# A change to a kernel

A Trainium2 kernel in raw Bass. Each change is traced through the code before it is run; then its result is given, and at the end why.

## The inputs

From the reference program:

~~~python
D_MODEL = 2048
BATCH = 1
SEQ = 256
DEPTH = 1
BRANCH_W = D_MODEL // 2
N_BRANCHES = 3
CONV_A_WIDTH = 31
ATT_PATTERNS = ((128, 1), (512, 4), (2048, 16))
ATT_GROUPS = len(ATT_PATTERNS)
ATT_HEADS = 8
ATT_HEAD_DIM = BRANCH_W // ATT_HEADS
ATT_W = ATT_GROUPS * ATT_HEADS * ATT_HEAD_DIM
ATT_BLOCK = 128
CONV_C_WIDTH = 3
OFF_Q = 2 * BRANCH_W
OFF_K = OFF_Q + ATT_W
OFF_V = OFF_K + ATT_W
OFF_C = OFF_V + ATT_W
OFF_G = OFF_C + 3 * BRANCH_W
N_IN = OFF_G + N_BRANCHES * D_MODEL
MOE_EXPERTS = 64
MOE_TOPK = 8
MOE_GROUPS = 8
MOE_TOPK_GROUPS = 4
MOE_FFN = D_MODEL // 8
MOE_SHARED_FFN = MOE_FFN
MOE_ROUTED_SCALE = 2.5
MOE_BLOCK = 128
LN_EPS = 1e-5
NEG_INF = -1e30
kernel_name = "hybrid_gated_conformer_dilated_shortconv_moe"
_drawn_inputs = setup_inputs
def setup_inputs(seed: int = 0) -> dict:
    key = jax.random.key(seed)
    ks = jax.random.split(key, 21)
    L, D, F = DEPTH, D_MODEL, MOE_FFN
    beta = (8.0 * DEPTH) ** -0.25
    def nrm(k, shape, scale):
        return jax.random.normal(k, shape, jnp.float32) * scale
    return {
        "x": nrm(ks[0], (BATCH, SEQ, D), 1.0),
        "w_in": nrm(ks[1], (L, D, N_IN), D ** -0.5),
        "conv_a_w": nrm(ks[2], (L, CONV_A_WIDTH, BRANCH_W), CONV_A_WIDTH ** -0.5),
        "conv_a_b": nrm(ks[3], (L, BRANCH_W), 0.01),
        "ln_a_g": 1.0 + nrm(ks[4], (L, BRANCH_W), 0.01),
        "ln_a_b": nrm(ks[5], (L, BRANCH_W), 0.01),
        "conv_c_w": nrm(ks[6], (L, CONV_C_WIDTH, BRANCH_W), CONV_C_WIDTH ** -0.5),
        "w_branch": nrm(ks[7], (L, N_BRANCHES, BRANCH_W, D), BRANCH_W ** -0.5),
        "w_out": nrm(ks[8], (L, D, D), D ** -0.5 * beta),
        "ln1_g": 1.0 + nrm(ks[9], (L, D), 0.01),
        "ln1_b": nrm(ks[10], (L, D), 0.01),
        "router_w": nrm(ks[11], (L, D, MOE_EXPERTS), D ** -0.5),
        "router_bias": nrm(ks[12], (L, MOE_EXPERTS), 0.01),
        "w_gate": nrm(ks[13], (L, MOE_EXPERTS, D, F), D ** -0.5),
        "w_up": nrm(ks[14], (L, MOE_EXPERTS, D, F), D ** -0.5),
        "w_down": nrm(ks[15], (L, MOE_EXPERTS, F, D), F ** -0.5 * beta),
        "ws_gate": nrm(ks[16], (L, D, MOE_SHARED_FFN), D ** -0.5),
        "ws_up": nrm(ks[17], (L, D, MOE_SHARED_FFN), D ** -0.5),
        "ws_down": nrm(ks[18], (L, MOE_SHARED_FFN, D), MOE_SHARED_FFN ** -0.5 * beta),
        "ln2_g": 1.0 + nrm(ks[19], (L, D), 0.01),
        "ln2_b": nrm(ks[20], (L, D), 0.01),
    }
def setup_inputs(seed=0):
    import zlib
    import numpy as np
    out = dict(_drawn_inputs(seed))
    spreads = {}
    factors = {'conv_a_b': 3.419, 'ln_a_g': 4.488, 'ln_a_b': 10.77, 'ln2_g': 33.893, 'ln2_b': 33.377}
    for name, (base, spread) in spreads.items():
        noise = np.random.default_rng([zlib.crc32(name.encode()), seed]).standard_normal(out[name].shape)
        drawn = base * np.exp(spread * noise) if base else spread * noise
        out[name] = __import__('jax').numpy.asarray(drawn.astype(out[name].dtype))
    for name, factor in factors.items():
        out[name] = (out[name] * factor).astype(out[name].dtype)
    return out
~~~

## The kernel

This version passes the check below. Parts that the changes do not touch are left out, as marked.

~~~python
from contextlib import ExitStack
import concourse.bass as bass
from concourse import mybir
P = 128
F32 = mybir.dt.float32
F32R = mybir.dt.float32r
I32 = mybir.dt.int32
U32 = mybir.dt.uint32
ACT = mybir.ActivationFunctionType
ALU = mybir.AluOpType
AX_X = mybir.AxisListType.X
KB = 1024
# ... lines 13 to 25 left out
KNOWN = 4
WIDE = 96
NARROW = 32
RING = 6
# ... lines 30 to 32 left out
        self.ring = j % 4
        self.bank = j % 2
# ... lines 35 to 40 left out
def build(nc, x, w_in, conv_a_w, conv_a_b, ln_a_g, ln_a_b, conv_c_w, w_branch, w_out, ln1_g, ln1_b,
          router_w, router_bias, w_gate, w_up, w_down, ws_gate, ws_up, ws_down, ln2_g, ln2_b, out):
    DEPTH, D, N_IN = w_in.shape
    assert DEPTH == 1
    TOK = x.shape[1]
    TT = TOK // P
    KT = D // P
# ... lines 48 to 56 left out
    E = w_gate.shape[1]
    F = w_gate.shape[3]
    FT = F // P
    QUADS = E // 4 - 1
# ... lines 61 to 69 left out
    with ctx:
        base0 = -(-nc.sbuf_base // 32) * 32
        def at(name, shape, dt, kb):
            return nc.alloc_sbuf_tensor_at(name, shape, dt, offset=base0 + int(kb * KB))
# ... lines 74 to 104 left out
        ident = at("ident", [P, P], F32, 206.25)
# ... lines 106 to 132 left out
        ring = [at(f"ring{r}", [P, 2, 2048], F32, 16 * r) for r in range(RING)]
        h_hi = at("h_hi", [P, TT, D], F32R, 96)
        h_lo = at("h_lo", [P, TT, D], F32R, 112)
        h_turn = at("h_turn", [P, TT, D], F32, 176)
# ... lines 137 to 143 stand in the diff
        order_tie = at("order_tie", [P, E], F32, 198.5)
# ... lines 145 to 152 left out
        xt = at("xt", [P, KT, TOK], F32, 160)
# ... lines 154 to 165 left out
        extra = at("extra", [P, E], F32, 195.75)
# ... lines 167 to 189 left out
        before = at("before", [P, P], F32, 205.75)
        ps_proj = [nc.alloc_psum_tensor(f"ps_proj{r}", [P, 512], F32) for r in range(2)]
        ps_s = [nc.alloc_psum_tensor(f"ps_s{r}", [P, 1024], F32) for r in range(2)]
        ps_t = nc.alloc_psum_tensor("ps_t", [P, 1024], F32)
# ... lines 194 to 199 left out
        swing = [ps_t[:, 0:512], ps_t[:, 512:1024]]
# ... lines 201 to 205 left out
        out_banks = [gate_banks[0], gate_banks[1], proj_banks[1], proj_banks[0]]
        shared_bank = [ps_proj[0][:, :], ps_proj[1][:, :], swing[1], swing[0]] + y_bank
        tok_bank = swing[:1] + y_bank[2:] + swing[1:] + y_bank
        last_bank = swing + [ps_proj[0][:, :], ps_proj[1][:, :]]
        first_banks = [swing[(t if t < 4 else t + 1) % 2] for t in range(8)]
        quad_banks = [swing[1], ps_proj[0][:, :]] * 4
        rows_banks = [swing[1], ps_proj[1][:, :]] * 4
        job_banks = swing * 4
        x2 = x[0]
# ... lines 215 to 221 left out
        sh_gate_v = ws_gate.rearrange("e (p t) f -> e p (t f)", p=P)
        sh_up_v = ws_up.rearrange("e (p t) f -> e p (t f)", p=P)
        sh_down_v = ws_down.rearrange("e (t p) c -> e p t c", p=P)
        s_x = [sem(f"s_x{tt}") for tt in range(TT)]
        s_par, s_const, s_residue, s_turned, s_xhi, s_xlo = map(sem, (
# ... lines 227 to 229 left out
        s_hi, s_lo, s_mm = map(sem, ("s_hi", "s_lo", "s_mm"))
# ... lines 231 to 241 left out
        s_hturn, s_tokact, s_tokdve, s_hhi, s_hlo, s_rw, s_logit, s_score, s_chosen, s_count, s_counted, s_tab, s_bias = map(
            sem, ("s_hturn", "s_tokact", "s_tokdve", "s_hhi", "s_hlo", "s_rw", "s_logit", "s_score", "s_chosen", "s_count",
                  "s_counted", "s_tab", "s_bias"))
        s_tokturn, s_shgu, s_shsig, s_shhid, s_shturn, s_shht, s_shd, s_shacc = map(sem, (
            "s_tokturn", "s_shgu", "s_shsig", "s_shhid", "s_shturn", "s_shht", "s_shd", "s_shacc"))
        s_w = [sem(f"s_w{r}") for r in range(RING)]
        s_jobw = [sem(f"s_jobw{r}") for r in range(RING)]
        s_first_down = [sem(f"s_first_down{j}") for j in range(2)]
        s_first_rows = sem("s_first_rows")
        s_unit, s_select, s_gathered, s_xt, s_wmm, s_slotw, s_sig, s_hidden, s_hturned, s_ht = map(sem, (
            "s_unit", "s_select", "s_gathered", "s_xt", "s_wmm", "s_slotw", "s_sig", "s_hidden", "s_hturned", "s_ht"))
        s_spread, s_spreadt, s_yhi, s_ylo, s_comb, s_acc = map(sem, (
            "s_spread", "s_spreadt", "s_yhi", "s_ylo", "s_comb", "s_acc"))
        s_ln2p, s_done, s_turned_par, s_par_t, s_jobs, s_jobsel = map(sem, (
            "s_ln2p", "s_done", "s_turned_par", "s_par_t", "s_jobs", "s_jobsel"))
        s_stats, s_eps, s_rowchunk, s_yhic, s_yloc, s_mean, s_square, s_root, s_again, s_jobdone = map(sem, (
# ... lines 258 to 263 stand in the diff
        def seg(name, n, length, base, sums_before):
            return {"name": name, "n": n, "len": length, "base": base, "sums": sums_before,
                    "unroll": name in BY_TOKEN + ("aval", "cc")}
        segs, units, sums_units = [], 0, 0
# ... lines 268 to 318 left out
        def stream(eng, per_unit, evacuate, after, evicts_first=()):
# ... lines 320 to 346 left out
        LAST_OUT = KT // 4 - 1
        PAIRS = 2 * QUADS
# ... lines 349 to 372 stand in the diff
            shared_down()
# ... lines 374 to 381 left out
        def is_light(q):
            return isinstance(q, int) and q == 1
# ... lines 384 to 387 left out
        def selected(q):
            return 4 * q if isinstance(q, int) and q < 3 else 4 * q + 2
# ... lines 390 to 421 left out
        def _(sp):
# ... lines 423 to 430 left out
            for s in segs:
                def body(i, s=s):
                    for c in range(s["len"] // 2):
                        u = unit_of(s, i, 2 * c)
                        if is_first_unit(u):
                            whole = raw[u.raw][:, :].rearrange("p (t c) -> p t c", t=KT)
                            for h, landed in enumerate((s_raw_first, s_raw[u.raw])):
                                part = slice(h * (KT // 2), (h + 1) * (KT // 2))
                                sp.dma_start(whole[:, part, :], chunk(s["name"], i, c)[:, part, :]).then_inc(landed, 16)
                            continue
                        if not u.first:
                            sp.wait_ge(s_lo, u.n - 2)
                        if by_token(s["name"]):
                            dst = raw[u.raw][:, :].rearrange("p (t c) -> p t c", t=CT)
                        else:
                            dst = raw[u.raw][:, :].rearrange("p (t c) -> p t c", t=KT)
                        sp.dma_start(dst, chunk(s["name"], i, c)).then_inc(s_raw[u.raw], 16)
                body(0)
                if s["name"] == "qk0":
# ... lines 450 to 473 stand in the diff
                else:
                    experts = [sp.value_load(expert_at[0:1, bass.ds(first_place(q) + m, 1)], min_val=0, max_val=E - 1)
                               for m in range(8 if is_light(q) else 4)]
# ... lines 477 to 517 stand in the diff
            n_jobs = job_count(sp)
            for_more_jobs(sp, n_jobs, load_job)
            for tt in range(TT):
                for half in range(2):
                    cols = slice(half * (D // 2), (half + 1) * (D // 2))
                    sp.wait_ge(s_out[tt], half + 1)
                    sp.dma_start(out2[tt * P:(tt + 1) * P, cols], acc[:, tt, cols]).then_inc(s_done, 16)
            sp.wait_ge(s_done, 16 * 4)
        @block.gpsimd
        def _(pool):
            pool.memset(ident[:, :], 0.0).then_inc(s_pool, 1)
# ... lines 529 to 591 left out
        def _(act):
# ... lines 593 to 716 left out
            def turn_rows(tt):
                act.wait_ge(s_shifted[tt], 1)
                nc.scalar.activation(h_turn[:, tt, :].rearrange("p (t q) -> p t q", t=KT),
                                     acc[:, tt, :].rearrange("p (q t) -> p t q", t=KT), ACT.Copy).then_inc(s_hturn, 1)
# ... lines 721 to 742 left out
            def take_gathered(q, first, banks):
                for t in range(first, first + 4):
                    act.wait_ge(s_gathered, 8 * q + t + 1)
# ... lines 746 to 752 stand in the diff
                    act.wait_ge(s_hidden, p)
                nc.scalar.activation(gate_sig[:, :], ps_proj[k][:, 0:F], ACT.Silu).then_inc(s_sig, 1)
            def take_hidden(p):
                act.wait_ge(s_hturned, p + 1)
                nc.scalar.activation(ht[:, :, :], swing[0][:, 0:F].rearrange("p (f c) -> p f c", f=FT),
                                     ACT.Copy).then_inc(s_ht, 1)
            def take_spread(n):
                act.wait_ge(s_spread, n + 1)
                nc.scalar.activation(spread_t[:, :, :], swing[int(is_first(n))].rearrange("p (k c) -> p k c", k=2),
                                     ACT.Copy).then_inc(s_spreadt, 1)
            def take_rows(p, y, extra):
# ... lines 764 to 783 stand in the diff
            def quad(q, extra):
                silu(2 * q, 0, extra)
                if is_first(q):
                    take_spread(q)
                take_hidden(2 * q)
# ... lines 789 to 794 stand in the diff
                    return
                take_gathered(q + 1, 0, quad_banks)
                take_hidden(2 * q + 1)
                take_gathered(q + 1, 4, quad_banks)
# ... lines 799 to 801 left out
            def job_spread(i, bank):
                act.wait_ge(s_spread, QUADS + i + 1)
                nc.scalar.activation(spread_t[:, 0, :], bank[:, 0:TOK], ACT.Copy).then_inc(s_spreadt, 1)
            for c in range(4):
# ... lines 806 to 812 stand in the diff
                    act.wait_ge(s_gathered, job_tokens(i) + t + 1)
                    nc.scalar.activation(xt[:, 4 * t:4 * t + 4, 0:2 * SLOTS], swing[t % 2].rearrange("p (a c) -> p a c", a=4),
                                         ACT.Copy).then_inc(s_xt, 1)
# ... lines 816 to 822 stand in the diff
# ... lines 823 to 832 left out
        def _(dve):
# ... lines 834 to 1127 left out
            def places_of_experts():
                dve.wait_ge(s_counted, 1)
                dve.wait_ge(s_table, 8)
                step(nc.vector.scalar_tensor_tensor(out=order_key[:, :], in0=count_of[:, :], scalar=float(E),
                                                    in1=order_tie[:, :], op0=ALU.mult, op1=ALU.add))
                batch((nc.vector.tensor_tensor(compared[:, :], order_key[0:E, :], ident[0:E, 0:E], ALU.mult),
                       nc.vector.tensor_tensor(counted_by[:, :], count_of[0:E, :], ident[0:E, 0:E], ALU.mult)))
                batch((nc.vector.tensor_reduce(key_col, compared[:, :], AX_X, ALU.add),
                       nc.vector.tensor_reduce(count_col, counted_by[:, :], AX_X, ALU.add)))
                step(nc.vector.tensor_scalar(compared[:, :], order_key[0:E, :], key_col, None, ALU.is_gt))
                nc.vector.tensor_scalar(count_rows[:, :], ones[0:E, :], count_col, None, ALU.mult).then_inc(s_order, 1)
                step(nc.vector.tensor_reduce(rank_col, compared[:, :], AX_X, ALU.add))
                nc.vector.tensor_scalar(place_of[:, :], rank_at[0:E, :], rank_col, None, ALU.is_equal).then_inc(s_order, 1)
            def take_tables():
                dve.wait_ge(s_turntab, 1)
                nc.vector.tensor_copy(turned_tables[:, :, :], ps_proj[1][0:E, :].rearrange("p (a c) -> p a c", c=P)
                                      ).then_inc(s_order, 1)
# ... lines 1145 to 1208 left out
            def weights_of_slots(q, bank):
                dve.wait_ge(s_wmm, q + 1)
                n = 8 if is_light(q) else 4
                for k in range(2):
                    if is_light(q):
                        parts = [(begin, end, 4 * k + a) for begin, end, a in parts_of(2)]
                    elif is_mixed(q):
                        parts = [(0, WIDE, k), (WIDE, P, k + 2)]
                    else:
                        parts = [(a * SLOTS, (a + 1) * SLOTS, 2 * k + a) for a in range(2)]
                    for begin, end, column in parts:
                        halves = bank[begin:end, 2 * n * k:2 * n * (k + 1)].rearrange("p (h e) -> p e h", h=2)
                        nc.vector.tensor_reduce(slot_w[begin:end, k:k + 1], halves[:, column, :], AX_X, ALU.add
                                                ).then_inc(s_slotw, 1)
# ... lines 1223 to 1228 left out
            def take_rows(p, y):
                for half in range(2):
                    dve.wait_ge(s_yhi, 2 * p + half + 1)
                    cols = slice(half * 1024, (half + 1) * 1024)
                    nc.vector.tensor_tensor(y_lo[y][:, cols], y_half[half][:, :], y_hi[y][:, cols].bitcast(F32),
                                            ALU.subtract).then_inc(s_ylo, 1)
            def add_up(n, tt, banks):
                for c in range(4):
                    u = n + 4 * tt + c
                    dve.wait_ge(s_comb, u + 1)
                    cols = acc[:, tt, c * 512:(c + 1) * 512]
                    nc.vector.tensor_tensor(cols, banks[4 * tt + c], cols, ALU.add).then_inc(s_acc, 1)
            def select_job(i):
                dve.wait_ge(s_spread, QUADS + i)
                for a in range(2):
                    e = dve.value_load(job_expert[0:1, bass.ds(2 * i + a, 1)], min_val=0, max_val=E - 1)
                    first = dve.value_load(job_first[0:1, bass.ds(2 * i + a, 1)], min_val=0, max_val=TOK)
                    for tt in range(TT):
                        nc.vector.tensor_scalar(select[:, tt, a * SLOTS:(a + 1) * SLOTS],
                                                iota_slot[:, bass.ds(first, SLOTS)],
                                                slot_of[:, tt, bass.ds(e, 1)], None, ALU.is_equal).then_inc(s_jobsel, 1)
                    nc.vector.tensor_copy(quad_w[:, :, 0, a:a + 1], weight[:, :, bass.ds(e, 1)]).then_inc(s_jobsel, 1)
                    dve.wait_ge(s_jobsel, 8 * i + 4 * a + 3)
                    nc.vector.tensor_tensor(quad_w[:, :, 1, a:a + 1], weight[:, :, bass.ds(e, 1)],
                                            quad_w[:, :, 0, a:a + 1].bitcast(F32), ALU.subtract).then_inc(s_jobsel, 1)
# ... lines 1254 to 1273 stand in the diff
            def quad(q, extra):
# ... lines 1275 to 1278 left out
                else:
                    dve.wait_ge(s_scaled, 2)
                    if not (isinstance(q, int) and q == 1):
                        dve.wait_ge(s_acc, 8 * (q - 1))
# ... lines 1283 to 1287 left out
                    count_jobs()
# ... lines 1289 to 1296 stand in the diff
            quads(dve, quad, add_shared)
            n_jobs = job_count(dve)
            dve.wait_ge(s_acc, 8 * (QUADS - 1))
# ... lines 1300 to 1302 left out
            for c in range(4):
                dve.wait_ge(s_yhic, c + 1)
                cols = slice(c * 512, (c + 1) * 512)
                nc.vector.tensor_tensor(y_lo[0][:, cols], y_bank[c], y_hi[0][:, cols].bitcast(F32),
                                        ALU.subtract).then_inc(s_yloc, 1)
            dve.wait_ge(s_acc, 8 * QUADS)
            for tt in range(TT):
                for c in range(4):
                    n = 4 * tt + c
                    cols = acc[:, tt, c * 512:(c + 1) * 512]
# ... lines 1313 to 1315 left out
            def one_job(i):
# ... lines 1317 to 1324 left out
                for half in range(2):
                    dve.wait_ge(s_yhi, 2 * (PAIRS + i - 1) + half + 1)
                    cols = slice(half * 1024, (half + 1) * 1024)
# ... lines 1328 to 1355 left out
        def _(pe):
# ... lines 1357 to 1569 left out
            def logits(tt):
                for t in range(KT):
                    if t % 4 == 0 and tt == 0:
                        pe.wait_ge(s_tokact, t // 4 + 1)
                    elif t % 4 == 0:
                        pe.wait_ge((s_tokact, s_tokdve)[t // 4 % 2], (5, 1, 6, 2)[t // 4])
# ... lines 1576 to 1598 stand in the diff
            pe.matmul(count(0), before[:, :], chosen[:, 0, :], start=True, stop=True)
            pe.matmul(count(1), ones[:, :], chosen[:, 0, :], start=True, stop=False)
# ... lines 1601 to 1609 stand in the diff
                        pe.wait_ge(s_xt, 8 * q + t - 1)
                    for a in range(2):
                        c = (2 * t + a) * P
                        for i, (h, tt) in enumerate(((h_hi, 0), (h_hi, 1), (h_lo, 0), (h_lo, 1))):
                            ins = pe.matmul(banks[t][:, a * TOK:(a + 1) * TOK], h[:, tt, c:c + P],
                                            select[:, tt, :], start=(i == 0), stop=(i == 3))
                    ins.then_inc(s_gathered, 1)
            def slot_weights(q, bank):
                n = 8 if is_light(q) else 4
                for k in range(2):
                    for tt in range(TT):
                        ins = pe.matmul(bank[:, 2 * n * k:2 * n * (k + 1)], select[:, tt, k * P:(k + 1) * P],
                                        quad_w[:, tt, :, 0:n], start=(tt == 0), stop=(tt == TT - 1))
                ins.then_inc(s_wmm, 1)
# ... lines 1624 to 1640 stand in the diff
                for tt in range(TT):
                    ins = pe.transpose(ps_proj[1][0:E, (TT * m + tt) * P:(TT * m + tt + 1) * P], table[:, tt, :], ident[:, :])
            ins.then_inc(s_turntab, 1)
            def place_tables():
                pe.wait_ge(s_order, 3)
                for m in range(2 * TT + 2):
                    rows = turned_tables[:, m, :] if m < 2 * TT else (expert_no, count_rows)[m - 2 * TT][:, :]
# ... lines 1648 to 1654 stand in the diff
                    tt, cols = n // 4, slice(n % 4 * 512, (n % 4 + 1) * 512)
                    if n == 3:
                        pe.wait_ge(s_slotw, weighted(QUAD_SHARED))
                    elif n == 4:
# ... lines 1659 to 1681 stand in the diff
                        ins = pe.matmul(ps_proj[k][begin:end, j // 2 * F:(j // 2 + 1) * F],
                                        xt[:, j % 2 * (KT // 2) + t, 2 * k * SLOTS + begin:2 * k * SLOTS + end],
                                        w[a][:, t * F:(t + 1) * F], start=(j % 2 == 0 and t == 0),
                                        stop=(j % 2 == 1 and t == KT // 2 - 1))
                ins.then_inc(s_unit, 2 if is_light_pair(p) else 1)
            def turn_hidden(p):
                pe.wait_ge(s_hidden, p + 1)
                for f in range(FT):
                    ins = pe.transpose(swing[0][:, f * P:(f + 1) * P], hidden[:, f * P:(f + 1) * P], ident[:, :])
                ins.then_inc(s_hturned, 1)
# ... lines 1692 to 1699 left out
            def down(p, j, w, by_chunk=False, more=False):
                if j == 4:
                    pe.wait_ge(s_ht, p + 1)
                    if not is_first_pair(p):
                        pe.wait_ge(s_yhi, 2 * (p - more))
                        pe.wait_ge(s_ylo, 2 * (p - more))
                f = j - 4
                for c in range(4):
                    for begin, end, a in parts_of(p):
                        ins = pe.matmul(y_bank[c][begin:end, :], ht[:, f, begin:end],
                                        w[a][:, c * 512:(c + 1) * 512], start=(f == 0), stop=(f == FT - 1))
                    if by_chunk and j == 5 and c < 3:
                        ins.then_inc(s_rowchunk, 1)
                if not is_first_pair(p):
                    ins.then_inc(s_unit, 2 if is_light_pair(p) else 1)
                elif j == 5:
                    ins.then_inc(s_first_rows, 1)
# ... lines 1717 to 1729 left out
            def quad(q, extra):
                p = 2 * q
                pe.wait_ge(s_xt, 8 * (q + 1))
                if extra:
                    pe.wait_ge(s_shacc, 8)
# ... lines 1735 to 1741 stand in the diff
                    pe.wait_ge(s_ylo, 2 * p)
# ... lines 1743 to 1747 left out
                turn_hidden(p)
                if not is_first(q):
                    combine(8 * (q - 1), 1, both_pairs, rows_banks)
# ... lines 1751 to 1757 stand in the diff
                else:
# ... lines 1759 to 1765 stand in the diff
                    pe.wait_ge(s_ylo, 2 * p)
                    pe.wait_ge(s_hidden, p)
                    combine(8 * q, 0, [(0, 1)], quad_banks)
                    turn_hidden(p)
# ... lines 1770 to 1776 stand in the diff
                    pe.wait_ge(s_spreadt, 1)
                gather_part(q + 1, 0, 4, quad_banks)
                pe.wait_ge(s_spreadt, q + 1)
                turn_hidden(p)
                gather_part(q + 1, 4, 4, quad_banks)
# ... lines 1782 to 1788 stand in the diff
            for tt in range(TT):
                for c in range(4):
                    n = 4 * tt + c
                    pe.wait_ge(s_yloc, c + 1)
                    if n >= 4:
                        pe.wait_ge(s_acc, 8 * QUADS + n - 3)
# ... lines 1795 to 1853 left out
~~~

## The check

Each version is built for the chip and then run in the instruction-level simulator with its race detector on. The run must end, and the outputs must be finite and agree with the reference within bounds. A version can fail by a data race, a semaphore race, a deadlock, NaN or inf, wrong values, a read of memory that it has not written, or a refusal by the build. The simulator fills memory that was never written with NaN and refuses most reads of bytes that still belong to an earlier tile. The race detector takes semaphore waits and drains, with what follows from them, as order. Queue order serves between TensorE's matmuls and transposes, except in the row-tile case below; on another engine it does not order a compute instruction's write after an earlier compute instruction's read, whatever the distance. It also counts as data races, when nothing orders them, two engines on one PSUM bank and 32-partition quadrant, reads included; two matmuls from different row tiles of one tiling mode into one bank and quadrant; and two Pool instructions in which different Q7 cores both read or both write the same 16 partitions, the cores being counted from each operand's start partition. A wait on an engine's compute instruction covers its earlier compute instructions. Most reads of SBUF or PSUM bytes last written under another tensor's name are refused, padding included.

## Change 1, to the kernel above

~~~diff
--- before.py
+++ after.py
@@ -137,7 +137,8 @@
         y_hi = [at(f"y_hi{r}", [P, D], F32R, 128 + 8 * r) for r in range(2)]
         y_lo = [at(f"y_lo{r}", [P, D], F32R, 176 + 8 * r) for r in range(2)]
         sh_ht = [at(f"sh_ht{f}", [P, TOK], F32, kb) for f, kb in ((0, 192), (1, 197.5))]
-        sh_hidden = [at(f"sh_hidden{r}", [P, F], F32, 203.5 + r) for r in range(2)]
+        sh_hidden = at("sh_hidden", [P, F], F32, 195.75)
+        unit_rows = at("unit_rows", [P, P], F32R, 205.75)
         first_downs = [at("first_down0", [P, 2, 2048], F32, 128), at("first_down1", [P, 2, 2048], F32, 176)]
         rw = at("rw", [P, KT, E], F32, 198.5)
         job_table = at("job_table", [P, MAX_JOBS, E], F32, 136)
@@ -258,6 +259,7 @@
             "s_stats", "s_eps", "s_rowchunk", "s_yhic", "s_yloc", "s_mean", "s_square", "s_root", "s_again", "s_jobdone"))
         s_out = [sem(f"s_out{tt}") for tt in range(TT)]
         s_shifted = [sem(f"s_shifted{tt}") for tt in range(TT)]
+        s_unitrows, s_shgather, s_shxt = map(sem, ("s_unitrows", "s_shgather", "s_shxt"))
         s_order, s_turntab, s_placed, s_perm, s_table = map(sem, ("s_order", "s_turntab", "s_placed", "s_perm", "s_table"))
         s_pool, s_dve = map(sem, ("s_pool", "s_dve"))
         BY_TOKEN = ("v0", "v1", "gb", "out")
@@ -349,24 +351,25 @@
         QUAD_SHARED = 2
         def is_light_pair(p):
             return isinstance(p, int) and p in (2, 3)
-        def unit_number(p, j, extra):
+        def unit_number(p, j):
             if is_light_pair(p):
-                return 12 * (p - 1) + 2 * j
-            return 6 * p + j + extra + (0 if isinstance(p, int) and p < 2 else 12)
-        def unit_slot(j, extra):
-            return (j + extra) % RING
-        def unit_loads(p, j, extra):
-            return p + (j + extra) // RING + (1 if isinstance(p, int) and p < 2 else 3)
-        def light_slot(j, g):
-            return (2 * j + g) % RING
-        def light_loads(p, j, g):
-            return 2 * (p - 1) + (2 * j + g) // RING + 1
+                return 10 + 2 * j + (p - 2) * (12 + (2 if j >= 4 else 0))
+            if isinstance(p, int) and p < 2:
+                return 4 * p + j
+            return 6 * p + j + 13
+        def unit_slot(p, j):
+            return (unit_number(p, j) if isinstance(p, int) and p < 2 else j + 5) % RING
+        def unit_loads(p, j):
+            if isinstance(p, int) and p < 2:
+                return unit_number(p, j) // RING + 1
+            return p + (1 if j == 0 else 2 if j == 5 else 4)
+        def light_slot(p, j, g):
+            return ((4 + 2 * j) % RING if p == 2 else 2 * j % 4) + g
+        def light_loads(p, j):
+            return (10 + 2 * j) // RING + 1 if p == 2 else 5 + j // 2
+        SHARED_SLOTS = (4, 5)
         def is_first_pair(p):
             return isinstance(p, int) and p == 0
-        def slot_and_loads(p, j, extra):
-            if is_first_pair(p):
-                return j + 2, 1
-            return unit_slot(j, extra), unit_loads(p, j, extra)
         def quads(eng, body, shared_down):
             body(0, 0)
             body(1, 0)
@@ -450,24 +453,24 @@
                     load_parameters()
                 with sp.Fori(1, s["n"]) as i:
                     body(i)
-            for n, v in enumerate((sh_gate_v, sh_up_v)):
-                sp.wait_ge(s_lo, units - 2 + 2 * n)
-                for a in range(2):
-                    sp.dma_start(ring[n][:, a, :], v[0:1, :, a * 2048:(a + 1) * 2048].rearrange("e p m -> (e p) m")
-                                 ).then_inc(s_w[n], 16)
-            sp.wait_ge(s_mm, units)
             def pair_source(j, e):
                 if j < 4:
                     return (gate_v, up_v)[j // 2][e, :, bass.ds(j % 2 * 2048, 2048)]
                 return down_v[e, :, bass.ds(j - 4, 1), :].rearrange("e p t c -> e p (t c)")
             def load_light(p, experts):
                 for j in range(6):
+                    sp.wait_ge(s_unit, unit_number(p, j) - RING + 2 if p == 2 else 20 + 2 * j)
                     for g in range(2):
-                        sp.wait_ge(s_unit, unit_number(p, j, 0) + g - RING + 1)
-                        r = light_slot(j, g)
+                        r = light_slot(p, j, g)
                         for a in range(2):
                             sp.dma_start(ring[r][:, a, :], pair_source(j, bass.ds(experts[2 * g + a], 1)
                                                                        ).rearrange("e p m -> (e p) m")).then_inc(s_w[r], 16)
+            def load_shared_in():
+                sp.wait_ge(s_unit, unit_number(2, 4))
+                for r, v in zip(SHARED_SLOTS, (sh_gate_v, sh_up_v)):
+                    for a in range(2):
+                        sp.dma_start(ring[r][:, a, :], v[0:1, :, a * 2048:(a + 1) * 2048].rearrange("e p m -> (e p) m")
+                                     ).then_inc(s_w[r], 16)
             def load_quad(q, extra):
                 if is_first(q):
                     experts = [E - KNOWN + m for m in range(4)]
@@ -477,41 +480,44 @@
                 for k in range(2):
                     p = 2 * q + k
                     if is_light(q):
+                        if k == 1:
+                            load_shared_in()
                         load_light(p, experts[4 * k:4 * k + 4])
                         continue
                     pair = (experts[k], experts[2 + k]) if is_mixed(q) else (experts[2 * k], experts[2 * k + 1])
                     for j in range(6):
                         if is_first_pair(p) and j >= 4:
                             continue
-                        n = j + 2 if is_first_pair(p) else unit_number(p, j, extra)
-                        if not (isinstance(n, int) and n < RING):
+                        n = unit_number(p, j)
+                        if isinstance(n, int) and n < 2:
+                            sp.wait_ge(s_lo, units - 2 + 2 * n)
+                        elif isinstance(n, int) and n == 2:
+                            sp.wait_ge(s_mm, units)
+                        elif not (isinstance(n, int) and n < RING):
                             sp.wait_ge(s_unit, n - RING + 1)
-                        r = slot_and_loads(p, j, extra)[0]
+                        r = unit_slot(p, j)
                         for a in range(2):
                             sp.dma_start(ring[r][:, a, :], pair_source(j, bass.ds(pair[a], 1)).rearrange("e p m -> (e p) m")
                                          ).then_inc(s_w[r], 16)
-                        if isinstance(n, int) and n in (RING - 1, RING + 1):
-                            f = n // RING
-                            if f == 0:
-                                sp.wait_ge(s_shifted[1], 1)
-                            else:
-                                sp.wait_ge(s_hlo, 2)
-                            sp.dma_start(first_downs[f][:, :, :], pair_source(4 + f, bass.ds(E - KNOWN, 2)
-                                                                              ).rearrange("e p m -> p e m")
-                                         ).then_inc(s_first_down[f], 16)
+                        if isinstance(n, int) and n == RING - 1:
+                            for f, (moved, count) in enumerate(((s_shifted[1], 1), (s_hlo, 2))):
+                                sp.wait_ge(moved, count)
+                                sp.dma_start(first_downs[f][:, :, :], pair_source(4 + f, bass.ds(E - KNOWN, 2)
+                                                                                  ).rearrange("e p m -> p e m")
+                                             ).then_inc(s_first_down[f], 16)
                 if is_first(q):
                     sp.wait_ge(s_perm, 1)
             def load_shared_down():
-                sp.wait_ge(s_unit, unit_number(2 * QUAD_SHARED, 0, 0) - RING + 1)
+                sp.wait_ge(s_unit, unit_number(2 * QUAD_SHARED, 0) - RING)
                 for f in range(FT):
-                    sp.dma_start(ring[0][:, f, :], sh_down_v[0][:, f, :]).then_inc(s_w[0], 16)
+                    sp.dma_start(ring[4][:, f, :], sh_down_v[0][:, f, :]).then_inc(s_w[4], 16)
             quads(sp, load_quad, load_shared_down)
             def load_job(i):
                 at_place = [sp.value_load(job_expert[0:1, bass.ds(2 * i + a, 1)], min_val=0, max_val=E - 1) for a in range(2)]
                 e = [sp.value_load(expert_at[0:1, bass.ds(at_place[a], 1)], min_val=0, max_val=E - 1) for a in range(2)]
                 for j in range(6):
-                    sp.wait_ge(s_unit, unit_number(PAIRS + i, j, 1) - RING + 1)
-                    r = unit_slot(j, 1)
+                    sp.wait_ge(s_unit, unit_number(PAIRS + i, j) - RING + 1)
+                    r = unit_slot(PAIRS + i, j)
                     for a in range(2):
                         sp.dma_start(ring[r][:, a, :], pair_source(j, bass.ds(e[a], 1)).rearrange("e p m -> (e p) m")
                                      ).then_inc(s_jobw[r], 16)
@@ -746,7 +752,7 @@
                     nc.scalar.activation(xt[:, 2 * t:2 * t + 2, :].rearrange("p a c -> p (a c)"), banks[t],
                                          ACT.Copy).then_inc(s_xt, 1)
             def silu(p, k, extra):
-                act.wait_ge(s_unit, RING if is_first_pair(p) else unit_number(p, 4, extra))
+                act.wait_ge(s_unit, unit_number(p, 3) + (2 if is_light_pair(p) else 1))
                 if is_first_pair(p):
                     act.wait_ge(s_order, 2)
                 else:
@@ -764,20 +770,27 @@
                 if is_first_pair(p):
                     act.wait_ge(s_first_rows, 1)
                 else:
-                    act.wait_ge(s_unit, unit_number(p + 1, 0, extra))
+                    act.wait_ge(s_unit, unit_number(p, 5) + (2 if is_light_pair(p) else 1))
                 if isinstance(p, int) and p == 1:
                     act.wait_ge(s_jobs, 1)
                 for half in range(2):
                     nc.scalar.activation(y_hi[y][:, half * 1024:(half + 1) * 1024], y_half[half][:, :],
                                          ACT.Copy).then_inc(s_yhi, 1)
-            for tt in range(TT):
-                act.wait_ge(s_unit if tt else s_shgu, tt + 1)
-                nc.scalar.activation(sh_hidden[tt][:, :], ps_proj[tt][:, 0:F], ACT.Silu).then_inc(s_shsig, 1)
             take_gathered(0, 0, first_banks)
-            act.wait_ge(s_shturn, 1)
-            for f in range(FT):
-                nc.scalar.activation(sh_ht[f][:, :], swing[0][:, f * TOK:(f + 1) * TOK], ACT.Copy).then_inc(s_shht, 1)
             take_gathered(0, 4, first_banks)
+            def take_turned(tt):
+                for t in range(4):
+                    act.wait_ge(s_shgather, 4 * tt + t + 1)
+                    nc.scalar.activation(xt[:, 4 * t:4 * t + 4, tt * P:(tt + 1) * P],
+                                         swing[(t + 1) % 2].rearrange("p (a c) -> p a c", a=4), ACT.Copy).then_inc(s_shxt, 1)
+            def shared_silu(tt):
+                act.wait_ge(s_shgu, tt + 1)
+                nc.scalar.activation(sh_hidden[:, :], ps_proj[0][:, 0:F], ACT.Silu).then_inc(s_shsig, 1)
+            def take_shared_hidden(tt):
+                act.wait_ge(s_shturn, tt + 1)
+                for f in range(FT):
+                    nc.scalar.activation(sh_ht[f][:, tt * P:(tt + 1) * P], swing[0][:, f * P:(f + 1) * P],
+                                         ACT.Copy).then_inc(s_shht, 1)
             for tt in range(TT):
                 act.wait_ge(s_tokturn, 4 * (tt + 1))
                 nc.scalar.activation(acc[:, tt, :], acc[:, tt, :], ACT.Copy, scale=ALPHA).then_inc(s_scaled, 1)
@@ -789,6 +802,19 @@
                 if not is_first(q):
                     take_spread(q)
                 take_rows(2 * q, int(is_last(q)), extra)
+                if is_light(q):
+                    take_turned(0)
+                    shared_silu(0)
+                    silu(2 * q + 1, 1, extra)
+                    take_shared_hidden(0)
+                    take_turned(1)
+                    shared_silu(1)
+                    take_hidden(2 * q + 1)
+                    take_rows(2 * q + 1, 1, extra)
+                    take_shared_hidden(1)
+                    take_gathered(q + 1, 0, quad_banks)
+                    take_gathered(q + 1, 4, quad_banks)
+                    return
                 silu(2 * q + 1, 1, extra)
                 if is_last(q):
                     take_hidden(2 * q + 1)
@@ -806,7 +832,7 @@
                 if c < 3:
                     act.wait_ge(s_rowchunk, c + 1)
                 else:
-                    act.wait_ge(s_unit, unit_number(PAIRS, 0, 1))
+                    act.wait_ge(s_unit, unit_number(PAIRS, 0))
                 nc.scalar.activation(y_hi[0][:, c * 512:(c + 1) * 512], y_bank[c], ACT.Copy).then_inc(s_yhic, 1)
             def one_job(i):
                 for t in range(4):
@@ -816,7 +842,7 @@
                 job_spread(i, swing[1])
                 silu(PAIRS + i, 0, 1)
                 take_hidden(PAIRS + i)
-                act.wait_ge(s_unit, unit_number(PAIRS + i + 1, 0, 1))
+                act.wait_ge(s_unit, unit_number(PAIRS + i + 1, 0))
                 for half in range(2):
                     nc.scalar.activation(y_hi[0][:, half * 1024:(half + 1) * 1024], y_half[half][:, :],
                                          ACT.Copy).then_inc(s_yhi, 1)
@@ -1254,20 +1280,21 @@
             weights_of_tokens()
             select_quad(0, False)
             leave_rows(1)
-            for tt in range(TT):
-                dve.wait_ge(s_shsig, tt + 1)
-                nc.vector.tensor_tensor(sh_hidden[tt][:, :], ps_proj[tt][:, F:2 * F], sh_hidden[tt][:, :],
-                                        ALU.mult).then_inc(s_shhid, 1)
+            dve.wait_ge(s_count, 1)
+            nc.vector.tensor_copy(unit_rows[:, :], ident[:, :]).then_inc(s_unitrows, 1)
             places_of_experts()
             weights_of_slots(0, swing[1])
             take_tables()
+            def shared_product(tt):
+                dve.wait_ge(s_shsig, tt + 1)
+                nc.vector.tensor_tensor(sh_hidden[:, :], ps_proj[0][:, F:2 * F], sh_hidden[:, :], ALU.mult).then_inc(s_shhid, 1)
             def add_shared():
                 dve.wait_ge(s_acc, 8 * (QUAD_SHARED - 1))
                 for n in range(8):
                     if n < 7:
                         dve.wait_ge(s_shd, n + 1)
                     else:
-                        dve.wait_ge(s_unit, unit_number(2 * QUAD_SHARED, 0, 1))
+                        dve.wait_ge(s_unit, unit_number(2 * QUAD_SHARED, 0))
                     cols = acc[:, n // 4, n % 4 * 512:(n % 4 + 1) * 512]
                     nc.vector.tensor_tensor(cols, shared_bank[n], cols, ALU.add).then_inc(s_shacc, 1)
                 dve.wait_ge(s_shacc, 8)
@@ -1289,8 +1316,15 @@
                 take_rows(2 * q, int(is_last(q)))
                 if is_first(q):
                     job_tables()
+                if is_light(q):
+                    shared_product(0)
                 product(2 * q + 1, 1)
                 if is_last(q):
+                    return
+                if is_light(q):
+                    shared_product(1)
+                    take_rows(2 * q + 1, 1)
+                    weights_of_slots(q + 1, swing[0])
                     return
                 weights_of_slots(q + 1, swing[0])
                 take_rows(2 * q + 1, 1)
@@ -1576,23 +1610,49 @@
                     ins = pe.matmul(swing[0][:, tt * E:(tt + 1) * E], xt[:, t, tt * P:(tt + 1) * P], rw[:, t, :],
                                     start=(t == 0), stop=(t == KT - 1))
                 return ins
-            def shared_in(n, tt):
-                w = ring[n][:, :, :].rearrange("p a m -> p (a m)")
-                for t in range(KT):
-                    ins = pe.matmul(ps_proj[tt][:, n * F:(n + 1) * F], xt[:, t, tt * P:(tt + 1) * P],
-                                    w[:, t * F:(t + 1) * F], start=(t == 0), stop=(t == KT - 1))
-                return ins
+            def turn_rows(tt):
+                pe.wait_ge(s_unitrows, 1)
+                for t in range(4):
+                    if t >= 2:
+                        pe.wait_ge(s_shxt, 4 * tt + t - 1)
+                    elif t == 1 and tt == 1:
+                        pe.wait_ge(s_shht, 2)
+                    for b in range(4):
+                        c = (4 * t + b) * P
+                        pe.matmul(swing[(t + 1) % 2][:, b * P:(b + 1) * P], h_hi[:, tt, c:c + P], unit_rows[:, :],
+                                  start=True, stop=False)
+                        ins = pe.matmul(swing[(t + 1) % 2][:, b * P:(b + 1) * P], h_lo[:, tt, c:c + P], unit_rows[:, :],
+                                        start=False, stop=True)
+                    ins.then_inc(s_shgather, 1)
+            def shared_in(tt):
+                pe.wait_ge(s_shxt, 4 * tt + 4)
+                if tt == 0:
+                    pe.wait_ge(s_hidden, 3)
+                else:
+                    pe.wait_ge(s_shhid, 1)
+                for n, r in enumerate(SHARED_SLOTS):
+                    pe.wait_ge(s_w[r], 32 * 4)
+                    w = ring[r][:, :, :].rearrange("p a m -> p (a m)")
+                    for t in range(KT):
+                        ins = pe.matmul(ps_proj[0][:, n * F:(n + 1) * F], xt[:, t, tt * P:(tt + 1) * P],
+                                        w[:, t * F:(t + 1) * F], start=(t == 0), stop=(t == KT - 1))
+                ins.then_inc(s_shgu, 1)
+                if tt == 1:
+                    pe.wait_ge(s_shgu, 2)
+                    pe.sem_inc(s_unit, 2)
+            def turn_shared_hidden(tt):
+                pe.wait_ge(s_shhid, tt + 1)
+                for f in range(FT):
+                    ins = pe.transpose(swing[0][:, f * P:(f + 1) * P], sh_hidden[:, f * P:(f + 1) * P], ident[:, :])
+                ins.then_inc(s_shturn, 1)
             for tt in range(TT):
                 last_columns(tt)
             turn_tokens(0)
             pe.wait_ge(s_rw, 16)
             logits(0)
-            pe.wait_ge(s_w[0], 32)
             pe.wait_ge(s_osum, 4)
-            shared_in(0, 0)
             turn_tokens(1)
             logits(1).then_inc(s_logit, 1)
-            shared_in(0, 1).then_inc(s_unit, 1)
             pe.wait_ge(s_chosen, 1)
             pe.wait_ge(s_tab, 2)
             count = lambda k: swing[1][:, k * E:(k + 1) * E]
@@ -1601,9 +1661,6 @@
             pe.matmul(count(1), before[:, :], chosen[:, 1, :], start=False, stop=True)
             pe.matmul(count(2), ones[:, :], chosen[:, 0, :], start=True, stop=False)
             pe.matmul(count(2), ones[:, :], chosen[:, 1, :], start=False, stop=True).then_inc(s_count, 1)
-            pe.wait_ge(s_w[1], 32)
-            shared_in(1, 0).then_inc(s_shgu, 1)
-            shared_in(1, 1).then_inc(s_unit, 1)
             def gather_part(q, first, n, banks):
                 for t in range(first, first + n):
                     if t >= 2:
@@ -1624,17 +1681,7 @@
             pe.wait_ge(s_select, 4)
             pe.wait_ge(s_hlo, 2)
             gather_part(0, 0, 4, first_banks)
-            pe.wait_ge(s_shhid, 2)
-            pe.wait_ge(s_xt, 3)
-            for f in range(FT):
-                for tt in range(TT):
-                    ins = pe.transpose(swing[0][:, f * TOK + tt * P:f * TOK + (tt + 1) * P],
-                                       sh_hidden[tt][:, f * P:(f + 1) * P], ident[:, :])
-            ins.then_inc(s_shturn, 1)
-            pe.wait_ge(s_xt, 4)
-            gather_part(0, 4, 1, first_banks)
-            pe.wait_ge(s_shht, 2)
-            gather_part(0, 5, 3, first_banks)
+            gather_part(0, 4, 4, first_banks)
             pe.wait_ge(s_xt, 7)
             slot_weights(0, swing[1])
             for m, table in enumerate((slot_of, weight)):
@@ -1648,7 +1695,8 @@
                     ins = pe.matmul(ps_proj[1][:, m * E:(m + 1) * E], rows, place_of[:, :], start=True, stop=True)
                 ins.then_inc(s_placed, 1)
             def shared_down():
-                pe.wait_ge(s_w[0], 32 * unit_loads(2 * QUAD_SHARED, 0, 0))
+                pe.wait_ge(s_w[4], 32 * 5)
+                pe.wait_ge(s_shht, 4)
                 pe.wait_ge(s_xt, 8 * (QUAD_SHARED + 1))
                 pe.wait_ge(s_hidden, 2 * QUAD_SHARED)
                 for n in range(8):
@@ -1659,23 +1707,24 @@
                         pe.wait_ge(s_yhi, 4 * QUAD_SHARED)
                         pe.wait_ge(s_ylo, 4 * QUAD_SHARED)
                     for f in range(FT):
-                        ins = pe.matmul(shared_bank[n], sh_ht[f][:, tt * P:(tt + 1) * P], ring[0][:, f, cols],
+                        ins = pe.matmul(shared_bank[n], sh_ht[f][:, tt * P:(tt + 1) * P], ring[4][:, f, cols],
                                         start=(f == 0), stop=(f == FT - 1))
                     ins.then_inc(s_shd if n < 7 else s_unit, 1)
-            def wait_for_unit(p, j, extra):
+            def wait_for_unit(p, j):
                 if is_light_pair(p):
                     for g in range(2):
-                        pe.wait_ge(s_w[light_slot(j, g)], 32 * light_loads(p, j, g))
-                    return [ring[light_slot(j, a // 2)][:, a % 2, :] for a in range(4)]
+                        pe.wait_ge(s_w[light_slot(p, j, g)], 32 * light_loads(p, j))
+                    return [ring[light_slot(p, j, a // 2)][:, a % 2, :] for a in range(4)]
                 if is_first_pair(p) and j >= 4:
                     pe.wait_ge(s_first_down[j - 4], 16)
                     return [first_downs[j - 4][:, a, :] for a in range(2)]
-                slot, loads = slot_and_loads(p, j, extra)
-                pe.wait_ge(s_w[slot], 32 * loads)
+                slot = unit_slot(p, j)
+                pe.wait_ge(s_w[slot], 32 * unit_loads(p, j))
                 return [ring[slot][:, a, :] for a in range(2)]
             def wait_for_job(i, j):
-                pe.wait_ge(s_jobw[unit_slot(j, 1)], 32 * (i + 1))
-                return [ring[unit_slot(j, 1)][:, a, :] for a in range(2)]
+                slot = unit_slot(PAIRS + i, j)
+                pe.wait_ge(s_jobw[slot], 32 * (i + 1))
+                return [ring[slot][:, a, :] for a in range(2)]
             def gate_up(p, j, k, w):
                 for t in range(KT // 2):
                     for begin, end, a in parts_of(p):
@@ -1735,7 +1784,7 @@
                 if not is_first(q):
                     pe.wait_ge(s_hidden, p - 1)
                 for j in range(4):
-                    gate_up(p, j, 0, wait_for_unit(p, j, extra))
+                    gate_up(p, j, 0, wait_for_unit(p, j))
                 if not is_first(q):
                     pe.wait_ge(s_slotw, weighted(q))
                     pe.wait_ge(s_yhi, 2 * p)
@@ -1751,7 +1800,12 @@
                     pe.wait_ge(s_ht, p + 1)
                     turn_selects(swing[0])
                 for j in (4, 5):
-                    down(p, j, wait_for_unit(p, j, extra))
+                    down(p, j, wait_for_unit(p, j))
+                if is_light(q):
+                    pe.wait_ge(s_acc, 8)
+                    pe.wait_ge(s_spreadt, 2)
+                    turn_rows(0)
+                    shared_in(0)
                 p = 2 * q + 1
                 if is_first(q):
                     pe.wait_ge(s_perm, 2)
@@ -1759,7 +1813,7 @@
                     pe.wait_ge(s_hidden, p - 1)
                     pe.wait_ge(s_acc, 8 * q)
                 for j in range(4):
-                    gate_up(p, j, 1, wait_for_unit(p, j, extra))
+                    gate_up(p, j, 1, wait_for_unit(p, j))
                 if is_last(q):
                     pe.wait_ge(s_spreadt, q + 1)
                     pe.wait_ge(s_yhi, 2 * p)
@@ -1770,7 +1824,21 @@
                     combine(8 * q, 1, [(0, 1)], quad_banks)
                     pe.wait_ge(s_ht, p + 1)
                     for j in (4, 5):
-                        down(p, j, wait_for_unit(p, j, extra), True)
+                        down(p, j, wait_for_unit(p, j), True)
+                    return
+                if is_light(q):
+                    turn_shared_hidden(0)
+                    turn_rows(1)
+                    shared_in(1)
+                    turn_hidden(p)
+                    pe.wait_ge(s_ht, p + 1)
+                    for j in (4, 5):
+                        down(p, j, wait_for_unit(p, j))
+                    turn_shared_hidden(1)
+                    pe.wait_ge(s_select, selected(q + 2))
+                    pe.wait_ge(s_shht, 4)
+                    gather_part(q + 1, 0, 8, quad_banks)
+                    slot_weights(q + 1, swing[0])
                     return
                 pe.wait_ge(s_select, selected(q + 2))
                 if is_first(q):
@@ -1782,7 +1850,7 @@
                 pe.wait_ge(s_ht, p + 1)
                 slot_weights(q + 1, swing[0])
                 for j in (4, 5):
-                    down(p, j, wait_for_unit(p, j, extra))
+                    down(p, j, wait_for_unit(p, j))
             quads(pe, quad, shared_down)
             n_jobs = job_count(pe)
             pe.wait_ge(s_acc, 8 * QUADS)
~~~

### Trace

1. Hunks in order.
- Tensors: `sh_hidden` becomes one [P,F] buffer at 195.75; `unit_rows` (F32R, 512 B) is added at 205.75.
- Three semaphores are added: `s_unitrows`, `s_shgather`, `s_shxt`.
- `unit_number`, `unit_slot`, `unit_loads`, `light_slot`, `light_loads` are renumbered; `SHARED_SLOTS` is (4, 5).
- SP: the early shared loads go; `load_shared_in` sits between pairs 2 and 3; both first downs follow n = 5; the shared down goes to ring[4].
- ACT: wait values change; the early shared silu and turn go; a light-quad branch is added.
- DVE: `unit_rows` copy, `shared_product`, a light-quad branch.
- PE: `turn_rows`, a new `shared_in`, `turn_shared_hidden`; the early shared matmuls and transposes go with their waits; a light branch is added.

2. Unit counts. Pair 0 has units 0..3 and pair 1 has 4..9. Pair 2 is 10 + 2j, so 10..21. Pair 3 is 22, 24, 26, 28, then 32, 34. Does something count 30 and 31? `pe.sem_inc(s_unit, 2)` after `shared_in(1)` does, behind `pe.wait_ge(s_shgu, 2)`, which covers the earlier matmuls. Pair 3 ends at 36, `shared_down` makes 37, and pair 4 starts at 6·4+13 = 37. Pair 30 gives 193, as in the old formula. The numbers agree.

3. Slots and load counts.
- Slot 4 is loaded by unit 4, pair 2 j=0, pair 2 j=3, shared gate, shared down, pair 4 j=5: loads 1, 2, 3, 4, 5, 6. The waits say 1, 2, 3, `32 * 4`, `32 * 5`, and p+2 = 6.
- Slot 0 is loaded by units 0 and 6, pair 2 j=1 and j=4, then pair 3 j=0, 2, 4: 1..7; pair 4 j=1 expects 4+4 = 8.
- Slot 5 takes shared up as load 4, and pair 4 j=0 expects 5.

All match.

4. Is a slot overwritten early? Pair 2 waits 6+2j: j=0 needs units 4 and 5 finished, so 6. The shared loads wait 18, after pair 2 j=3 (units 16, 17). Pair 3 waits 20+2j: j=0 needs pair 2 j=4 finished (20), and j=5 needs pair 3 j=3 finished (30). The shared down waits 31, met only by the jump to 32. Pair 4 j=0 waits 32 for slot 5, and j=5 waits 37 for slot 4. The wait values close this.

5. `unit_rows` against `before`, same bytes. DVE's `dve.wait_ge(s_count, 1)` follows the matmuls that read `before`. PE reads `unit_rows` after `s_unitrows`, so the bytes were last written under that name. The copy from F32 to F32R is exact for 0 and 1.
`sh_hidden` overlays `extra`. The uses of `extra` are left out, so nothing is concluded from it.

6. Early PE region, where waits disappeared. The removed lines include `pe.wait_ge(s_shhid, 2)`, `pe.wait_ge(s_xt, 3)`, `pe.wait_ge(s_xt, 4)` and `pe.wait_ge(s_shht, 2)`. The new code is `gather_part(0, 0, 4, first_banks)` then `gather_part(0, 4, 4, first_banks)`. Did the removed `s_xt, 4` guard something beyond the shared transposes?

`first_banks = [swing[(t if t < 4 else t + 1) % 2] for t in range(8)]`, unchanged, gives:
- t = 0, 1, 2, 3: swing 0, 1, 0, 1
- t = 4, 5, 6, 7: swing 1, 0, 1, 0

So t=3 and t=4 both use swing[1].

7. The guard inside `gather_part` is `if t >= 2: pe.wait_ge(s_xt, 8 * q + t - 1)` with q = 0. At t=2 it waits 1 (t=0 evacuated, swing[0]): sufficient. At t=3 it waits 2 (t=1, swing[1]): sufficient. At t=4 it waits 3, which means t = 0, 1, 2 have been copied by ACT. The t=3 copy, the fourth increment of `s_xt`, reads swing[1] and is not covered.

PE issues the t=3 matmuls, needs only `s_xt` 3, and then writes swing[1] for t=4. ACT's `take_gathered(0, 0, first_banks)` waits `s_gathered` 4 and reads swing[1] for t=3. The increment that follows that read is the one nobody waits for before the t=4 write. Old code had `pe.wait_ge(s_xt, 4)` exactly there.

8. Could another order supply it? Between the two calls PE has no other wait, and queue order on PE says nothing about an ACT read. ACT's second `take_gathered(0, 4, first_banks)` waits for the t=4 gather but comes after the read, so it does not hold PE back. Nothing orders the read of t=3 with the write of t=4: same bank, same quadrants, same columns. The Trainium skill's PSUM page says a TensorE write and a ScalarE read of one bank and quadrant at once are a collision. This is a failure on the printed lines.

At t=5 the wait is 4 (swing[0], last t=2), and t=6 waits 5 (t=4): those are covered.

9. Remaining places, briefly. Light quad: `turn_rows(0)` writes swing[1] after `s_acc` 8 and swing[0] after `s_spreadt` 2; t=2 and t=3 wait `s_shxt` 1 and 2. For tt=1, t=0 follows `s_shxt` 4, and t=1 waits `s_shht` 2. ACT writes xt columns 0:128 after pair 2's gate and up, and 128:256 after pair 3's, since the gathers follow on PE.

10. `shared_in(0)` overwrites ps_proj[0] after `s_hidden` 3, and `shared_in(1)` after `s_shhid` 1. `shared_silu(1)` overwrites `sh_hidden` only after `s_shgu` 2, behind the tt=0 transposes. `gather_part(2, 0, 8, quad_banks)` starts after `s_shxt` 8 and `s_shhid` 2. `slot_weights` in swing[0] follows `s_shht` 4. These hold.

11. Cycles in quad 1. PE runs down(2), rows 0, shared 0, pair 3, hidden 0, rows 1, shared 1, turn 3, down(3), hidden 1, gather. ACT and DVE take the same things in the same order, and SP's next load never needs a later unit. No deadlock shows.

12. Weighing. The renumbering, the ring and the light branch hold on the printed lines. The `sh_hidden` overlay rests on hidden lines. The lost `pe.wait_ge(s_xt, 4)` leaves ACT's read of swing[1] for t=3 unordered with PE's t=4 write in the first gather, before any of the new shared code runs. The race detector should report it whatever the timing; a wrong value would be only a consequence. The forecast is a data race on that PSUM bank.

Verdict before the run: it fails with a data race (chance of passing: 3 in 100).

### Result

The version failed with a data race.

~~~text
PsumBankConflict: PSUM bank conflict (core 0): Activation READ(ps_t) and the earlier PE WRITE(ps_t) both use PSUM bank 7, partitions 0-31, and nothing orders them: the earlier instruction is PE instruction #5876 and engine Activation is only synchronized with PE instructions through #5871.
Prior Instruction I-10479 :  PE Matmult out=[dt.float32@ps_t_set+768:[[1024, 128], [1, 256]]] in=[dt.float32r@select_150_set:[[512, 128], [1, 256]], dt.float32r@h_hi_95_set+1152:[[4096, 128], [1, 128]]] start_tensor_calc=True stop_tensor_calc=False tile_size=(128, 128) tile_position=(0, 0) 
Current Instruction I-2401 : ACT Activation wait:S[s_gathered]>=4 out=[dt.float32@xt_119_set+1536:[[4096, 128], [1, 512]]] in=[dt.float32@ps_t_set+512:[[1024, 128], [1, 512]], 0, 1, 0] func=ActivationFunctionType.Copy  update:S[s_xt]++1
~~~

## Trying a fix

Steps 6 to 8 found it. Activation, released by `s_gathered` >= 4, reads ps_t columns 512:1024, bank 7, while the t=4 matmul, writing from column 768 after only `s_xt` 3, is unordered with it. The repair needs the fourth `s_xt` increment awaited between both gathers.

~~~diff
--- before.py
+++ after.py
@@ -1682,4 +1682,5 @@
             pe.wait_ge(s_hlo, 2)
             gather_part(0, 0, 4, first_banks)
+            pe.wait_ge(s_xt, 4)
             gather_part(0, 4, 4, first_banks)
             pe.wait_ge(s_xt, 7)
~~~

The fourth `s_xt` increment comes from the read of t=3, so the t=4 write to swing[1] now follows it. Activation needs only the four gathers already issued, so no cycle arises. Inside the call t=5 to t=7 wait 4, 5 and 6, which fit their banks. Other printed alternations are covered. The remaining risk is a hidden fault further on, chiefly `sh_hidden` over `extra` or other left-out buffers; a pass is more likely than not. Chance of passing: 77 in 100.

The patched version passed the check.

The pass confirms that the restored `pe.wait_ge(s_xt, 4)` cures the race and that no second fault lay behind it in this check; the patched version was not run on a chip. The wait adds exactly the missing order, takes back only the removal of that one wait, and keeps the rest of the change. It gives up the overlap of the t=4 gather with the t=3 copy, which was the race itself. A stronger guard for that t inside `gather_part` would also serve.

## Why change 1 failed

No two engines may use one PSUM bank and quadrant without order between them; the rule comes from the check and the Trainium skill's PSUM page. Before the change, the wait between the two gathers protected these lines. It was needed because the guard inside `gather_part` assumes strict alternation and `first_banks` breaks it at the join. By that page, an overlap on a chip would raise a collision error, and the reader would mostly get wrong data. Not run on a chip.

The trace in hindsight. The forecast was right, and step 7 decided it. Step 5 left the `sh_hidden` overlay on `extra` open because the uses of `extra` are left out. The patched version keeps that overlay, the renumbering and the light branch, so the check raises nothing against steps 2 to 5 and 9 to 11. What a chip does with them is not run.

To carry over. When a block that used a PSUM bank between two stages is removed together with its waits, redo the bank rotation across the join: for each write, compare its wait count with the last reader of the same bank.
